# A change to a kernel

A Trainium2 kernel in raw Bass. Each change is traced through the code before it is run; then its result is given, and at the end why.

## The inputs

From the reference program:

~~~python
D_MODEL = 1024
BATCH = 1
SEQ = 2048
DEPTH = 1
SB_HEADS = 8
SB_HEAD_DIM = 64
SB_WIDTH = SB_HEADS * SB_HEAD_DIM
SB_BLOCK = 128
HG_HEADS = 4
HG_HEAD_DIM = 128
HG_WIDTH = HG_HEADS * HG_HEAD_DIM
HG_CHUNK = 64
CONV_WIDTH = 512
CONV_K = 3
N_BRANCH = 3
IN_COLS = 4 * SB_WIDTH + 4 * HG_WIDTH + 4 * CONV_WIDTH + N_BRANCH * D_MODEL
LN_EPS = 1e-5
RMS_EPS = 1e-6
kernel_name = "hybrid_sb_hgrn2_shortconv_deepnorm"
_drawn_inputs = setup_inputs
def setup_inputs(seed: int = 0) -> dict:
    key = jax.random.key(seed)
    ks = jax.random.split(key, 12)
    beta = (8.0 * DEPTH) ** -0.25
    def nrm(k, shape, scale):
        return jax.random.normal(k, shape, jnp.float32) * scale
    return {
        "x": nrm(ks[0], (BATCH, SEQ, D_MODEL), 1.0),
        "c": nrm(ks[1], (BATCH, D_MODEL), 1.0),
        "w_mod": nrm(ks[2], (DEPTH, D_MODEL, 3 * D_MODEL), 0.2 * D_MODEL ** -0.5),
        "b_mod": nrm(ks[3], (DEPTH, 3 * D_MODEL), 0.01),
        "w_in": nrm(ks[4], (DEPTH, D_MODEL, IN_COLS), D_MODEL ** -0.5),
        "conv_w": nrm(ks[5], (DEPTH, CONV_K, CONV_WIDTH), CONV_K ** -0.5),
        "hgrn_norm_w": 1.0 + nrm(ks[6], (DEPTH, HG_HEAD_DIM), 0.02),
        "lower_bounds": nrm(ks[7], (DEPTH, HG_WIDTH), 0.1),
        "w_branch": nrm(ks[8], (DEPTH, N_BRANCH, SB_WIDTH, D_MODEL), beta * SB_WIDTH ** -0.5),
        "w_out": nrm(ks[9], (DEPTH, D_MODEL, D_MODEL), beta * D_MODEL ** -0.5),
        "ln_g": 1.0 + nrm(ks[10], (DEPTH, D_MODEL), 0.02),
        "ln_b": nrm(ks[11], (DEPTH, D_MODEL), 0.02),
    }
def setup_inputs(seed=0):
    import zlib
    import numpy as np
    out = dict(_drawn_inputs(seed))
    spreads = {}
    factors = {'b_mod': 8.0, 'hgrn_norm_w': 8.0, 'ln_g': 2.922, 'ln_b': 2.83}
    for name, (base, spread) in spreads.items():
        noise = np.random.default_rng([zlib.crc32(name.encode()), seed]).standard_normal(out[name].shape)
        drawn = base * np.exp(spread * noise) if base else spread * noise
        out[name] = jnp.asarray(drawn.astype(out[name].dtype))
    for name, factor in factors.items():
        out[name] = (out[name] * factor).astype(out[name].dtype)
    return out
~~~

## The kernel

This version passes the check below. Parts that the changes do not touch are left out, as marked.

~~~python
from contextlib import ExitStack
import concourse.bass as bass
from concourse import mybir
F32 = mybir.dt.float32
F32R = mybir.dt.float32r
ACT = mybir.ActivationFunctionType
ALU = mybir.AluOpType
AX = mybir.AxisListType
P = 128
T = 2048
D = 1024
KD = D // P
TC = 512
NTC = T // TC
W = 512
WB = W // P
IN_COLS = 12 * W + 3 * D
NCB = IN_COLS // P
HEADS, DH = 8, 64
# ... lines 20 to 27 left out
def after(eng, sem, value):
    if isinstance(value, int) and value <= 0:
# ... lines 30 to 32 left out
def reached(eng, sem, count):
    if isinstance(count, int) and count <= 0:
        return
    eng.wait_ge(sem, count + LEAD)
def arrived(eng, sem, count, each=16):
    eng.wait_ge(sem, (count + 1) * each)
def modulation(nc, sem, g, c, w_mod, b_mod, scr):
    with ExitStack() as ctx:
        sb = lambda n, s, d=F32: ctx.enter_context(nc.sbuf_tensor(n, s, d))
        MC = 256
        NM = 3 * D // MC
# ... lines 44 to 65 left out
                    sp.dma_start(gate[:], b_mod[0, 2 * D:3 * D].partition_broadcast(P)).then_inc(b_loaded, 16)
            sp.wait_ge(mod_ready, NM)
            sp.dma_start(scr["gate"], gate[0:1, :]).then_inc(gate_stored, 16)
            sp.wait_ge(gate_stored, 16)
        @block.gpsimd
        def _(pool):
            nc.gpsimd.memset(ident[:], 0.0).then_inc(ident_zero, 1)
            pool.wait_ge(ident_zero, 1)
            nc.gpsimd.affine_select(out=ident[:], in_=ident[:], compare_op=ALU.not_equal, fill=1.0, base=0,
                                    pattern=[[-1, P]], channel_multiplier=1).then_inc(ident_ready, 1)
            pool.wait_ge(ident_ready, 1)
        @block.tensor
        def _(pe):
            pe.wait_ge(c_spread, 1)
            for m in range(NM):
                pe.wait_ge(wm_loaded[m % 3], 16 * (m // 3 + 1))
                if m >= 2:
                    pe.wait_ge(mod_ready, m - 1)
                for k in range(KD):
                    mm = nc.tensor.matmul(ps_mod[m % 2][:], c_rep[:, k, :], wm[m % 3][:, k, :],
                                          start=k == 0, stop=k == KD - 1)
                mm.then_inc(mod_summed, 1)
        @block.vector
        def _(dve):
            dve.wait_ge(c_loaded, 16)
            nc.vector.tensor_copy(c_rep[:], c_col[:].unsqueeze(2).to_broadcast([P, KD, P])).then_inc(c_spread, 1)
            dve.wait_ge(b_loaded, 32)
            for m in range(NM):
                dve.wait_ge(mod_summed, m + 1)
                at = m * MC
                cols = mod[:, at:at + MC] if at < 2 * D else gate[:, at - 2 * D:at - 2 * D + MC]
                nc.vector.scalar_tensor_tensor(cols, ps_mod[m % 2][:], 0.0 if at < D else 1.0, cols,
                                               ALU.add, ALU.add).then_inc(mod_ready, 1)
            dve.wait_ge(mod_ready, NM)
def modulated_input_and_values(nc, sem, g, x, w_in, scr):
    with ExitStack() as ctx:
        sb = lambda n, s, d=F32: ctx.enter_context(nc.sbuf_tensor(n, s, d))
        NT = T // P
        PIECE, RING = 2, 3
        NP = KD // PIECE
        xt = [sb(f"xt{i}", [P, D]) for i in range(2)]
        hm = [sb(f"hm{i}", [P, D]) for i in range(2)]
        stats = sb("stats", [P, 4, 12])
        count = sb("count", [P, 1])
        mv = sb("mv", [P, 4, 2])
        ve, std, rstd = sb("ve", [P, 4]), sb("std", [P, 4]), sb("rstd", [P, 4])
        w_raw = [sb(f"vw_raw{i}", [P, PIECE, W]) for i in range(RING)]
        w_hi = sb("vw_hi", [P, KD, W], F32R)
        w_lo = sb("vw_lo", [P, KD, W], F32R)
        v_hi = [sb(f"v_hi{i}", [P, W], F32R) for i in range(2)]
        v_lo = [sb(f"v_lo{i}", [P, W], F32R) for i in range(2)]
        ps_t = [ctx.enter_context(nc.psum_tensor(f"ps_t{i}", [P, 4, P], F32)) for i in range(4)]
        acc = [ctx.enter_context(nc.psum_tensor(f"v_acc{i}", [P, W], F32)) for i in range(2)]
        x_loaded = [sem(f"x_loaded{i}") for i in range(2)]
        w_loaded = [sem(f"vw_loaded{i}") for i in range(RING)]
        hi_stored = [sem(f"v_hi_stored{i}") for i in range(2)]
        lo_stored = [sem(f"v_lo_stored{i}") for i in range(2)]
        stats_done, mv_done, ve_done, std_done = sem("stats_done"), sem("mv_done"), sem("ve_done"), sem("std_done")
        rstd_done, xhat_done, scaled_done, hm_done = sem("rstd_done"), sem("xhat_done"), sem("scaled_done"), sem("hm_done")
        turned, hi_done, lo_done = sem("turned"), sem("hi_done"), sem("lo_done")
        w_hi_done, w_lo_done, w_used = sem("vw_hi_done"), sem("vw_lo_done"), sem("vw_used")
        acc_done, v_hi_done, v_lo_done = sem("v_acc_done"), sem("v_hi_done"), sem("v_lo_done")
        ident, mod, hT_hi, hT_lo = g["ident"], g["mod"], g["hT_hi"], g["hT_lo"]
        block = ctx.enter_context(nc.Block())
        def load_piece(eng, n):
            if n >= RING:
                reached(eng, w_lo_done, PIECE * (n - RING + 1))
            col, k = (VA if n < NP else IB) * P, n % NP * PIECE
            eng.dma_start(w_raw[n % RING][:], w_in[0, k * P:(k + PIECE) * P, col:col + W].rearrange("(k p) n -> p k n", p=P)
                          ).then_inc(w_loaded[n % RING], 16)
        @block.sync
        def _(sp):
            for s in (*hi_stored, *lo_stored):
                sp.sem_inc(s, 16)
            def load_x(i, u):
                reached(sp, xhat_done, 4 * i + u - 1)
                sp.dma_start(xt[u % 2][:], x[bass.ds((4 * i + u) * P, P), :]).then_inc(x_loaded[u % 2], 16)
            def store_v(i, u):
                reached(sp, v_lo_done, 4 * i + u + 1)
                rows = bass.ds((4 * i + u) * P, P)
# ... lines 146 to 155 stand in the diff
            with sp.Fori(0, 3) as i:
                for u in range(4):
                    load_x(i + 1, u)
                    store_v(i, u)
            for u in range(3):
                store_v(3, u)
            load_piece(sp, 2 * NP - 1)
            store_v(3, 3)
            with sp.Fori(0, NT // 2) as i:
                for u in range(2):
                    reached(sp, v_hi_done, 2 * i + u + 1 + NT)
                    sp.dma_start(scr["i"][bass.ds((2 * i + u) * P, P), :], v_hi[u][:].bitcast(F32)).then_inc(hi_stored[u], 16)
            for u in range(2):
                arrived(sp, hi_stored[u], NT)
                arrived(sp, lo_stored[u], NT // 2)
        @block.gpsimd
        def _(pool):
            for s in (hm_done, w_lo_done):
                pool.sem_inc(s, LEAD)
            def shift(i, u):
                reached(pool, scaled_done, 4 * i + u + 1)
                nc.gpsimd.tensor_tensor(hm[u % 2][:], hm[u % 2][:], mod[:, 0:D], ALU.add).then_inc(hm_done, 1)
            for k in range(KD):
# ... lines 179 to 187 stand in the diff
                    shift(i, u)
        @block.tensor
        def _(pe):
            for s in (turned, acc_done, w_used):
                pe.sem_inc(s, LEAD)
            def turn(i, u):
                reached(pe, hm_done, 4 * i + u + 1)
                reached(pe, lo_done, 2 * (4 * i + u) - 2)
                for half in range(2):
                    for k in range(4):
                        mm = nc.tensor.transpose(ps_t[2 * (u % 2) + half][:, k, :],
                                                 hm[u % 2][:, (4 * half + k) * P:(4 * half + k + 1) * P], ident[:])
                    mm.then_inc(turned, 1)
            def product(n):
                unit, t = divmod(n, NT)
                reached(pe, v_lo_done if n < NT + 2 else v_hi_done, n - 1)
                tok = slice(t * P, (t + 1) * P)
                for k in range(KD):
                    if t == 0:
                        reached(pe, w_lo_done, KD * unit + k + 1)
                    nc.tensor.matmul(acc[n % 2][:], hT_hi[:, k, tok], w_hi[:, k, :], start=k == 0, stop=False)
                    nc.tensor.matmul(acc[n % 2][:], hT_hi[:, k, tok], w_lo[:, k, :], start=False, stop=False)
                    mm = nc.tensor.matmul(acc[n % 2][:], hT_lo[:, k, tok], w_hi[:, k, :], start=False, stop=k == KD - 1)
                    if n == NT - 1 and k < KD - 1:
                        mm.then_inc(w_used, 1)
                mm.then_inc(acc_done, 1)
            turn(0, 0)
            for t in range(NT):
                if t + 1 < NT:
                    turn((t + 1) // 4, (t + 1) % 4)
                reached(pe, lo_done, 2 * (t + 1))
                product(t)
            for t in range(NT):
                product(NT + t)
        @block.scalar
        def _(act):
            for s in (std_done, hi_done, w_hi_done, v_hi_done):
                act.sem_inc(s, LEAD)
            def split_weights(unit, k):
                n = NP * unit + k // PIECE
                if k % PIECE == 0:
                    act.wait_ge(w_loaded[n % RING], 16 * (n // RING + 1))
                if unit:
                    if k < KD - 1:
                        reached(act, w_used, k + 1)
                    else:
                        reached(act, acc_done, NT)
                nc.scalar.activation(w_hi[:, k, :], w_raw[n % RING][:, k % PIECE, :], ACT.Copy).then_inc(w_hi_done, 1)
            def root(i, u):
                reached(act, ve_done, 4 * i + u + 1)
                nc.scalar.activation(std[:, u:u + 1], ve[:, u:u + 1], ACT.Sqrt).then_inc(std_done, 1)
            def high(i, u):
                for half in range(2):
                    reached(act, turned, 2 * (4 * i + u) + half + 1)
                    nc.scalar.activation(hT_hi[:, 4 * half:4 * half + 4, bass.ds((4 * i + u) * P, P)],
                                         ps_t[2 * (u % 2) + half][:], ACT.Copy).then_inc(hi_done, 1)
            def take(i, u):
                reached(act, acc_done, 4 * i + u + 1)
                arrived(act, hi_stored[u % 2], 2 * i + u // 2)
                nc.scalar.activation(v_hi[u % 2][:], acc[u % 2][:], ACT.Copy).then_inc(v_hi_done, 1)
            root(0, 0)
            for k in range(KD):
                split_weights(0, k)
                if k == 1:
                    root(0, 1)
            def steps(i, first=False, last=False):
                for u in range(4):
                    if not (first and u == 0):
                        if u < 3:
                            root(i, u + 1)
                        elif not last:
                            root(i + 1, 0)
                    high(i, u)
                    if u > 0:
                        take(i, u - 1)
                    elif not first:
                        take(i - 1, 3)
            steps(0, first=True)
            with act.Fori(1, 3) as i:
                steps(i)
# ... lines 268 to 277 left out
        def _(dve):
# ... lines 279 to 290 left out
            def normalise(i, u):
# ... lines 292 to 296 left out
                nc.vector.tensor_scalar(hm[u % 2][:], xt[u % 2][:], mv[:, u, 0:1], rstd[:, u:u + 1],
                                        ALU.subtract, ALU.mult).then_inc(xhat_done, 1)
                reached(dve, xhat_done, n + 1)
                nc.vector.tensor_tensor(hm[u % 2][:], hm[u % 2][:], mod[:, D:2 * D], ALU.mult).then_inc(scaled_done, 1)
            def low(i, u):
                for half in range(2):
                    reached(dve, hi_done, 2 * (4 * i + u) + half + 1)
                    at = bass.ds((4 * i + u) * P, P)
                    nc.vector.tensor_tensor(hT_lo[:, 4 * half:4 * half + 4, at], ps_t[2 * (u % 2) + half][:],
                                            hT_hi[:, 4 * half:4 * half + 4, at].bitcast(F32),
                                            ALU.subtract).then_inc(lo_done, 1)
            def take_low(i, u):
                reached(dve, v_hi_done, 4 * i + u + 1)
                arrived(dve, lo_stored[u % 2], 2 * i + u // 2)
                nc.vector.tensor_tensor(v_lo[u % 2][:], acc[u % 2][:], v_hi[u % 2][:].bitcast(F32), ALU.subtract
                                        ).then_inc(v_lo_done, 1)
            def steps(i, first=False, last=False):
                for u in range(4):
# ... lines 315 to 321 left out
                    elif not first:
# ... lines 323 to 325 left out
                    elif not first:
                        take_low(i - 1, u + 2)
            statistics(0, 0)
            steps(0, first=True)
# ... lines 330 to 334 left out
            for k in range(KD):
                reached(dve, w_hi_done, KD + k + 1)
                nc.vector.tensor_tensor(w_lo[:, k, :], w_raw[(NP + k // PIECE) % RING][:, k % PIECE, :],
                                        w_hi[:, k, :].bitcast(F32), ALU.subtract).then_inc(w_lo_done, 1)
            take_low(3, 3)
def project(nc, sem, g, w_in, scr, runs, tag):
    with ExitStack() as ctx:
# ... lines 342 to 435 left out
        def _(pool):
            with pool.Fori(0, TOTAL // 2) as i:
                for u in range(2):
                    pool.wait_ge(w_hi_done, 2 * i + u + 1)
                    nc.gpsimd.tensor_tensor(w_lo[u][:], w_raw[:], w_hi[u][:].bitcast(F32), ALU.subtract
                                            ).then_inc(w_lo_done, 1)
        @block.scalar
        def _(act):
# ... lines 444 to 449 left out
            for r, (cb, blocks, func, then, n0, a0, v0) in enumerate(plan):
# ... lines 451 to 463 left out
                first = 0
                if n0 == 0:
                    pair(0, TOTAL > 2)
                    first = 1
                last = blocks // 2 - 1
                if last > first:
                    with act.Fori(first, last) as i:
                        pair(i, True)
                if last >= first:
                    pair(last, r + 1 < len(plan))
        @block.vector
        def _(dve):
            lo_base = 0
            for r, (cb, blocks, func, then, n0, a0, v0) in enumerate(plan):
                if then is None:
                    continue
                def pair(i):
                    for u in range(2):
                        for tc in range(NTC):
# ... lines 483 to 485 left out
                            if then == "split":
                                after(dve, stored_lo[s], 16 * ((NTC // 2) * (lo_base + 2 * i + u) + tc // 2))
                                nc.vector.tensor_tensor(split_lo[s][:], acc[s][:], split_hi[s][:].bitcast(F32),
                                                        ALU.subtract).then_inc(dve_out, 1)
# ... lines 490 to 501 left out
class WovenColumns:
# ... lines 503 to 526 left out
    def split_high(self, act, n, part):
        if part == 0:
            act.wait_ge(self.w_loaded, 16 * (n + 1))
        reached(act, self.part_done, self.ALL * n - self.PARTS + part + 1 if not (isinstance(n, int) and n == 0) else 0)
        k = slice(part * self.KP, (part + 1) * self.KP)
        self.nc.scalar.activation(self.w_hi[:, k, :], self.w_raw[:, k, :], ACT.Copy).then_inc(self.w_hi_done, 1)
    def split_low(self, pool, n, part):
        reached(pool, self.w_hi_done, self.PARTS * n + part + 1)
        k = slice(part * self.KP, (part + 1) * self.KP)
        self.nc.gpsimd.tensor_tensor(self.w_lo[:, k, :], self.w_raw[:, k, :], self.w_hi[:, k, :].bitcast(F32),
                                     ALU.subtract).then_inc(self.w_lo_done, 1)
# ... lines 538 to 554 left out
    def take_low(self, dve, n, tc):
# ... lines 556 to 558 left out
        self.nc.vector.tensor_tensor(self.out_lo[s][:], self.acc[s][:], self.out[s][:].bitcast(F32), ALU.subtract
# ... lines 560 to 575 left out
def attention_and_gates(nc, sem, g_, w_in, scr):
    with ExitStack() as ctx:
# ... lines 578 to 580 left out
        NB = 3 * KD // HEADS
        SLOTS = NB * WovenColumns.ALL
# ... lines 583 to 615 left out
        def _(sp):
# ... lines 617 to 630 left out
            def load_q(h, g):
                cols, rows = slice(g * TC, (g + 1) * TC), bass.ds(h * DH, DH)
                reached(sp, z_done, NU * h + units_until(g - 1) if g >= 2 else NU * (h - 1) + units_until(g + 3))
                for tile, first, second in ((q_lh, "proj_lo", "proj"), (q_hl, "proj", "proj_lo")):
                    sp.dma_start(tile[g % 2][0:DH, :].bitcast(F32), scr[first][rows, cols]).then_inc(q_loaded[g % 2], 16)
# ... lines 636 to 651 left out
            def head(h, more):
                for n in range(SLOTS + 2):
                    if n % WovenColumns.ALL == 2 and n < SLOTS and (more or n < SLOTS - WovenColumns.ALL):
                        b = NB * h + n // WovenColumns.ALL + 1
                        gates.load(sp, b, (GA + b) * P)
                    if n % 4 == 1 and n >= 5:
                        m = (n - 5) // 4
                        b = NB * h + m // NTC
# ... lines 660 to 684 left out
            for s in gates.stored:
                arrived(sp, s, 2 * NB * HEADS)
        @block.tensor
        def _(pe):
            for s in (z_done, turned, av_done, folded, gates.part_done):
                pe.sem_inc(s, LEAD)
            def scores(h, u):
# ... lines 692 to 696 left out
                for q, first in ((q_hl, True), (q_lh, False)):
                    mm = nc.tensor.matmul(z_ps[u % 2][:, 0:width], q[g % 2][:, b * P:(b + 1) * P],
                                          k_hl[:, j * TC:j * TC + width], start=first, stop=not first)
# ... lines 700 to 724 left out
            with pe.Fori(0, HEADS) as h:
                for n in range(SLOTS):
                    if n < NU:
                        scores(h, n)
                    gates.multiply(pe, NB * h + n // WovenColumns.ALL, n // 4 % NTC, n % 4)
# ... lines 730 to 738 left out
        def _(act):
# ... lines 740 to 764 left out
            def head(h, more):
                for n in range(SLOTS + 1):
                    if n < NU:
                        sigmoids(h, n)
                    if n % 4 == 0 and n >= 4:
                        m = n // 4 - 1
                        gates.take(act, NB * h + m // NTC, m % NTC, ACT.Sigmoid)
                    r = (n - 1) % WovenColumns.ALL - 12
                    if n > 12 and r >= 0 and (more or n < SLOTS - 4):
                        split(NB * h + (n - 1) // WovenColumns.ALL + 1, r)
# ... lines 775 to 783 left out
        def _(dve):
# ... lines 785 to 813 left out
            def low(h, u):
# ... lines 815 to 818 left out
                nc.vector.tensor_tensor(aT_lo[:, 0:n, cols], t_ps[u % 2][:, 0:n, :], aT_hi[:, 0:n, cols].bitcast(F32),
                                        ALU.subtract).then_inc(lo_done, 1)
# ... lines 821 to 834 left out
        def _(pool):
# ... lines 836 to 850 left out
            def head(h, more):
                for n in range(SLOTS + 1):
# ... lines 853 to 855 left out
                    if n > 12 and r >= 0 and (more or n < SLOTS - 4):
                        gates.split_low(pool, NB * h + (n - 1) // WovenColumns.ALL + 1, r)
# ... lines 858 to 866 left out
def hgrn2_and_columns(nc, sem, g_, w_in, scr, lower_bounds, hgrn_norm_w):
    with ExitStack() as ctx:
# ... lines 869 to 931 left out
        def _(sp):
# ... lines 933 to 968 left out
            def chunk(i, split, following, first=False):
                if not first:
# ... lines 971 to 985 left out
            chunk(0, True, (QA + 2) * P, first=True)
# ... lines 987 to 1002 left out
        def _(pool):
# ... lines 1004 to 1020 left out
            def prepare_at(i, u):
# ... lines 1022 to 1032 left out
                nc.gpsimd.tensor_tensor(k[u][:], ones[:].unsqueeze(1).to_broadcast([P, HH, C]), pre[u][:], ALU.subtract
                                        ).then_inc(prepared, 1)
                nc.gpsimd.memset(suf[u][:], 1.0).then_inc(prepared, 1)
            def add_parts(i, u):
                c = 2 * i + u
                for n, H in enumerate(LEVELS):
# ... lines 1039 to 1044 left out
                    if n == 4 and u == 0 and not (isinstance(i, int) and i == 0):
# ... lines 1046 to 1064 left out
        def _(pe):
# ... lines 1066 to 1068 left out
            def multiply(half, n, b, split):
                if b is not None:
                    r = 2 * WovenColumns.PARTS * half + n
                    low = split or (isinstance(b, int) and b == N_SPLIT and r // 4 < 2)
# ... lines 1073 to 1178 left out
        def _(dve):
# ... lines 1180 to 1182 left out
            nc.vector.tensor_tensor(lb[:, 2, :], lb[:, 0, :], lb[:, 0, :], ALU.subtract).then_inc(lb_done, 1)
# ... lines 1184 to 1188 left out
            nc.vector.tensor_tensor(lb[:, 4, :], lb[:, 1, :], lb[:, 1, :], ALU.subtract).then_inc(lb_done, 1)
# ... lines 1190 to 1229 left out
            def front(i, u, b, split, before, before2):
                c = 2 * i + u
                reached(dve, prepared, 2 * (c + 1))
                for n, H in enumerate(LEVELS):
# ... lines 1234 to 1262 left out
                    if n == 2 and before2 is not None:
                        if u == 0 and split:
                            cols.take_low(dve, b, 1)
                        elif u == 1 and (split or (isinstance(b, int) and b == N_SPLIT)):
# ... lines 1267 to 1287 left out
def conv_and_merge(nc, sem, scr, conv_w, w_branch):
    with ExitStack() as ctx:
        sb = lambda n, s, d=F32: ctx.enter_context(nc.sbuf_tensor("m_" + n, s, d))
        s_ = lambda n: sem("m_" + n)
        NB, NM = 3, D // P
# ... lines 1293 to 1295 left out
        w_hi = sb("w_hi", [P, NB * WB, D], F32R)
        w_lo = sb("w_lo", [P, NB * WB, D], F32R)
        y_raw = sb("y_raw", [P, WB, TC])
        y_conv = sb("y_conv", [P, WB, TC])
# ... lines 1300 to 1304 left out
        y_hi = [sb(f"y_hi{b}", [P, WB, TC], F32R) for b in range(NB)]
        y_lo = [sb(f"y_lo{b}", [P, WB, TC], F32R) for b in range(NB)]
# ... lines 1307 to 1311 left out
        y_loaded, y_hi_done, y_lo_done = s_("y_loaded"), s_("y_hi_done"), s_("y_lo_done")
# ... lines 1313 to 1321 left out
        PER = NB * NM
        SUMS = (NB - 1) * NM
        @block.sync
        def _(sp):
            for s in stored:
                sp.sem_inc(s, 16)
            def load_y(tc, b):
                reached(sp, y_lo_done, NB * tc + 1 if b else NB * tc - 1)
# ... lines 1330 to 1349 left out
            def group(tc, first, more):
                for b in range(NB):
                    for m in range(NM):
                        p = NM * b + m
                        if p == 4 and not first:
# ... lines 1355 to 1357 left out
                        if first and p in (5, 7, 9):
# ... lines 1359 to 1380 left out
        def _(pe):
            pe.sem_inc(acc_done, LEAD)
            def product(b, m, k):
                wk, cols = WB * b + k, slice(m * P, (m + 1) * P)
                nc.tensor.matmul(acc[m % 4][:], w_hi[:, wk, cols], y_hi[b][:, k, :], start=k == 0, stop=False)
                nc.tensor.matmul(acc[m % 4][:], w_hi[:, wk, cols], y_lo[b][:, k, :], start=False, stop=False)
                mm = nc.tensor.matmul(acc[m % 4][:], w_lo[:, wk, cols], y_hi[b][:, k, :], start=False, stop=k == WB - 1)
                if k == WB - 1:
                    mm.then_inc(acc_done, 1)
            def group(tc, first):
                for b in range(NB):
                    if not (first and b == 0):
                        reached(pe, y_lo_done, NB * tc + b + 1)
                    else:
                        for k in range(WB):
                            if k < WB - 1:
                                pe.wait_ge(y0_lo_done, k + 1)
                            else:
                                reached(pe, y_lo_done, 1)
                            reached(pe, w_lo_done, k + 1)
                            for m in range(4):
                                product(b, m, k)
                    for m in range(4 if first and b == 0 else 0, NM):
                        reached(pe, gated, PER * tc + NM * b + m - 3)
                        for k in range(WB):
                            if first and m == 0 and b:
                                reached(pe, w_lo_done, WB * b + k + 1)
                            product(b, m, k)
            group(0, True)
            with pe.Fori(1, NTC) as tc:
                group(tc, False)
        @block.scalar
        def _(act):
            for s in (w_hi_done, y_hi_done):
                act.sem_inc(s, LEAD)
            def split_y(tc, b):
                if b < 2:
                    act.wait_ge(y_loaded, (2 * tc + b + 1) * 16)
                else:
                    reached(act, conv_step, CONV_STEPS * WB * (tc + 1))
                reached(act, acc_done, PER * (tc - 1) + NM * (b + 1) if b or not isinstance(tc, int) else 0)
                nc.scalar.activation(y_hi[b][:], (y_raw if b < 2 else y_conv)[:], ACT.Copy
                                     ).then_inc(y_hi_done, 1)
            def split_w(k):
                act.wait_ge(w_loaded[k % RAW], 16 * (k // RAW + 1))
                nc.scalar.activation(w_hi[:, k, :], w_raw[k % RAW][:], ACT.Copy).then_inc(w_hi_done, 1)
            def load_w(k):
                reached(act, w_lo_done, k - RAW + 1)
                nc.scalar.dma_start(w_raw[k % RAW][:], w_branch[0, k // WB, (k % WB) * P:(k % WB + 1) * P, :]
                                    ).then_inc(w_loaded[k % RAW], 16)
            for k in range(RAW):
                load_w(k)
            act.wait_ge(y_loaded, 16)
            for k in range(WB):
                nc.scalar.activation(y_hi[0][:, k, :], y_raw[:, k, :], ACT.Copy
                                     ).then_inc(y0_hi_done if k < WB - 1 else y_hi_done, 1)
                split_w(k)
                load_w(k + RAW)
            for k in range(WB, NB * WB):
                split_w(k)
                if k + RAW < NB * WB:
                    load_w(k + RAW)
                if k == BY_DVE:
                    split_y(0, 1)
            split_y(0, 2)
            with act.Fori(1, NTC) as tc:
                for b in range(NB):
                    split_y(tc, b)
        @block.gpsimd
        def _(pool):
            for s in (w_lo_done, y_lo_done):
                pool.sem_inc(s, LEAD)
            def split_y(n, b):
                reached(pool, y_hi_done, n + 1)
                nc.gpsimd.tensor_tensor(y_lo[b][:], (y_raw if b < 2 else y_conv)[:], y_hi[b][:].bitcast(F32), ALU.subtract
                                        ).then_inc(y_lo_done, 1)
            def conv_gate(tc, k):
                pool.wait_ge(conv_loaded, (WB * tc + k + 1) * 64)
                nc.gpsimd.tensor_tensor(post[:], post[:], z[:], ALU.mult).then_inc(post_done, 1)
            reached(pool, w_lo_done, BY_DVE)
            for k in range(BY_DVE, NB * WB):
                reached(pool, w_hi_done, k + 1)
                nc.gpsimd.tensor_tensor(w_lo[:, k, :], w_raw[k % RAW][:], w_hi[:, k, :].bitcast(F32), ALU.subtract
                                        ).then_inc(w_lo_done, 1)
                if k < BY_DVE + WB:
                    conv_gate(0, k - BY_DVE)
# ... lines 1467 to 1473 stand in the diff
                        conv_gate(tc + 1, k)
            group(0)
            with pool.Fori(1, NTC - 1) as tc:
                group(tc)
            split_y(NB * NTC - 1, 2)
        @block.vector
        def _(dve):
            for s in (gated, summed, conv_step):
                dve.sem_inc(s, LEAD)
            def convolve(tc, k):
                n = WB * tc + k
                done = CONV_STEPS * n
                dve.wait_ge(conv_loaded, (n + 1) * 64)
                reached(dve, conv_step, done)
                nc.vector.tensor_copy(prod[:, 0:TAPS - 1], halo[:, k, :]).then_inc(conv_step, 1)
                nc.vector.tensor_tensor(prod[:, TAPS - 1:], pre[:], u_[:], ALU.mult).then_inc(conv_step, 1)
                reached(dve, conv_step, done + 2)
                nc.vector.tensor_copy(halo[:, k, :], prod[:, TC:]).then_inc(conv_step, 1)
                reached(dve, y_lo_done, NB * tc)
                nc.vector.tensor_scalar(y_conv[:, k, :], prod[:, 0:TC], taps[:, 0, k:k + 1], None, ALU.mult
                                        ).then_inc(conv_step, 1)
                for t in range(1, TAPS):
                    reached(dve, conv_step, done + 3 + t)
                    nc.vector.scalar_tensor_tensor(y_conv[:, k, :], prod[:, t:t + TC], taps[:, t, k:k + 1], y_conv[:, k, :],
                                                   ALU.mult, ALU.add).then_inc(conv_step, 1)
                reached(dve, conv_step, done + 3 + TAPS)
                dve.wait_ge(post_done, n + 1)
                nc.vector.tensor_tensor(y_conv[:, k, :], y_conv[:, k, :], post[:], ALU.mult).then_inc(conv_step, 1)
            def split_w(k):
                reached(dve, w_hi_done, k + 1)
                nc.vector.tensor_tensor(w_lo[:, k, :], w_raw[k % RAW][:], w_hi[:, k, :].bitcast(F32), ALU.subtract
                                        ).then_inc(w_lo_done, 1)
            nc.vector.memset(halo[:], 0.0).then_inc(halo_zero, 1)
            for k in range(WB):
                if k < WB - 1:
                    dve.wait_ge(y0_hi_done, k + 1)
                else:
                    reached(dve, y_hi_done, 1)
                nc.vector.tensor_tensor(y_lo[0][:, k, :], y_raw[:, k, :], y_hi[0][:, k, :].bitcast(F32), ALU.subtract
                                        ).then_inc(y0_lo_done if k < WB - 1 else y_lo_done, 1)
                split_w(k)
            for k in range(WB, BY_DVE):
                split_w(k)
            dve.wait_ge(halo_zero, 1)
            dve.wait_ge(taps_loaded, 16 * TAPS)
            def group(tc, first, more):
                for b in range(NB):
                    for m in range(NM + 1):
                        if m < NM:
                            n = PER * tc + NM * b + m
                            reached(dve, acc_done, n + 1)
                            dve.wait_ge(g_loaded[m % 4], (tc * (PER // 4) + (NM * b + m) // 4 + 1) * 16)
                            if b == 0:
                                if m % HALF == 0:
                                    arrived(dve, stored[m // HALF], tc)
                                nc.vector.tensor_tensor(total[:, m, :], acc[m % 4][:], gate[m % 4][:], ALU.mult
                                                        ).then_inc(gated, 1)
                            else:
                                nc.vector.tensor_tensor(gate[m % 4][:], acc[m % 4][:], gate[m % 4][:], ALU.mult
                                                        ).then_inc(gated, 1)
                        if m > 0 and b > 0:
                            n = PER * tc + NM * b + m - 1
                            reached(dve, gated, n + 1)
                            nc.vector.tensor_tensor(total[:, m - 1, :], total[:, m - 1, :], gate[(m - 1) % 4][:], ALU.add
                                                    ).then_inc(summed, 1)
                        if more and NM * b + m in (11, 15, 19, 23) and m < NM:
# ... lines 1540 to 1545 stand in the diff
            group(NTC - 1, False, False)
def project_out(nc, sem, scr, w_out, ln_g, ln_b, x, out):
    with ExitStack() as ctx:
        sb = lambda n, s, d=F32: ctx.enter_context(nc.sbuf_tensor("o_" + n, s, d))
        s_ = lambda n: sem("o_" + n)
        TG = 256
        NG, HALF = T // TG, D // 2
        w_raw = [sb(f"w_raw{i}", [P, D]) for i in range(2)]
        w_hi = sb("w_hi", [P, KD, D], F32R)
        w_lo = sb("w_lo", [P, KD, D], F32R)
        m_raw = sb("m_raw", [P, KD, TG])
        m_hi = [sb(f"m_hi{i}", [P, KD, TG], F32R) for i in range(2)]
        m_lo = [sb(f"m_lo{i}", [P, KD, TG], F32R) for i in range(2)]
        gate, gam, bet = sb("gate", [P, D]), sb("gam", [P, D]), sb("bet", [P, D])
        xt = [sb(f"xt{i}", [P, D]) for i in range(2)]
        r = [sb(f"r{i}", [P, D]) for i in range(2)]
        o = [sb(f"o{i}", [P, D]) for i in range(2)]
        stats = sb("stats", [P, 12])
        count = sb("count", [P, 1])
        mv = sb("mv", [P, 2])
        small = sb("small", [P, 3])
        acc = [ctx.enter_context(nc.psum_tensor(f"o_acc{i}", [P, HALF], F32)) for i in range(4)]
        par_loaded = s_("par_loaded")
        w_loaded = [s_(f"w_loaded{i}") for i in range(2)]
        m_loaded = s_("m_loaded")
        x_loaded = [s_(f"x_loaded{i}") for i in range(2)]
        stored = [s_(f"stored{i}") for i in range(2)]
        w_hi_done, m_hi_done, m_lo_done = s_("w_hi_done"), s_("m_hi_done"), s_("m_lo_done")
        w_lo_done = [s_("w_lo_even"), s_("w_lo_odd")]
        m0_hi_done, m0_lo_done = s_("m0_hi_done"), s_("m0_lo_done")
        acc_done, scaled, summed, stats_done, mv_done = s_("acc_done"), s_("scaled"), s_("summed"), s_("stats_done"), s_("mv_done")
        ve_done, std_done, rstd_done, xhat_done, gam_done, bet_done = (
            s_(n) for n in ("ve_done", "std_done", "rstd_done", "xhat_done", "gam_done", "bet_done"))
        block = ctx.enter_context(nc.Block())
        @block.sync
        def _(sp):
            for s in (*stored, *x_loaded):
                sp.sem_inc(s, 16)
            def load_m(i):
                reached(sp, m_lo_done, i)
                sp.dma_start(m_raw[:], scr["m"][:, bass.ds(i * TG, TG)].rearrange("(k p) t -> p k t", p=P)
                             ).then_inc(m_loaded, 16)
            def load_x(i, u):
                reached(sp, summed, 2 * (2 * i + u - 1))
                sp.dma_start(xt[u][:], x[bass.ds((2 * i + u) * P, P), :]).then_inc(x_loaded[u], 16)
            load_m(0)
            load_m(1)
            sp.dma_start(gate[:], scr["gate"][0].partition_broadcast(P)).then_inc(par_loaded, 16)
            sp.dma_start(gam[:], ln_g[0].partition_broadcast(P)).then_inc(par_loaded, 16)
            sp.dma_start(bet[:], ln_b[0].partition_broadcast(P)).then_inc(par_loaded, 16)
            load_x(0, 0)
            load_x(0, 1)
            def group(i, more, x_more):
                if more:
                    load_m(i + 2)
                for u in range(2):
                    reached(sp, bet_done, 2 * i + u + 1)
                    sp.dma_start(out[0, bass.ds((2 * i + u) * P, P), :], o[u][:]).then_inc(stored[u], 16)
                    if x_more:
                        load_x(i + 1, u)
            with sp.Fori(0, NG - 2) as i:
                group(i, True, True)
            group(NG - 2, False, True)
            group(NG - 1, False, False)
            for s in stored:
                arrived(sp, s, NG)
        @block.tensor
        def _(pe):
            pe.sem_inc(acc_done, LEAD)
            def group(i, s):
                for u in range(2):
                    for half in range(2):
                        n = 8 * i + 4 * s + 2 * u + half
                        reached(pe, scaled, n - 3)
                        bank = acc[2 * u + half]
                        cols, tok = slice(half * HALF, (half + 1) * HALF), slice(u * P, (u + 1) * P)
                        if u == 0 and half == 0:
                            reached(pe, m_lo_done, 2 * i + s + 1)
                        for k in range(KD):
                            nc.tensor.matmul(bank[:], m_hi[s][:, k, tok], w_hi[:, k, cols], start=k == 0, stop=False)
# ... lines 1626 to 1685 left out
        def _(pool):
            for s in (m_lo_done, bet_done):
                pool.sem_inc(s, LEAD)
            def split_m(i, s):
                reached(pool, m_hi_done, 2 * i + s + 1)
                nc.gpsimd.tensor_tensor(m_lo[s][:], m_raw[:], m_hi[s][:].bitcast(F32), ALU.subtract).then_inc(m_lo_done, 1)
            def shift(i, s):
                for u in range(2):
                    n = 4 * i + 2 * s + u
                    reached(pool, gam_done, n + 1)
                    pool.wait_ge(stored[u], (2 * i + s + 1) * 16)
                    nc.gpsimd.tensor_tensor(o[u][:], r[u][:], bet[:], ALU.add).then_inc(bet_done, 1)
            for k in range(1, KD, 2):
                reached(pool, w_hi_done, k + 1)
                nc.gpsimd.tensor_tensor(w_lo[:, k, :], w_raw[k % 2][:], w_hi[:, k, :].bitcast(F32), ALU.subtract
# ... lines 1701 to 1703 left out
            shift(0, 0)
            split_m(1, 0)
            shift(0, 1)
            with pool.Fori(1, NG // 2 - 1) as i:
                split_m(i, 1)
                shift(i, 0)
                split_m(i + 1, 0)
                shift(i, 1)
            split_m(NG // 2 - 1, 1)
            shift(NG // 2 - 1, 0)
            shift(NG // 2 - 1, 1)
        @block.vector
        def _(dve):
            for s in (scaled, summed, stats_done, mv_done, ve_done, rstd_done, xhat_done, gam_done):
                dve.sem_inc(s, LEAD)
            for k in range(0, KD, 2):
# ... lines 1720 to 1723 left out
                nc.vector.tensor_tensor(m_lo[0][:, k:k + 2, :], m_raw[:, k:k + 2, :], m_hi[0][:, k:k + 2, :].bitcast(F32),
                                        ALU.subtract).then_inc(m0_lo_done if k < KD - 2 else m_lo_done, 1)
                reached(dve, w_hi_done, k + 1)
                nc.vector.tensor_tensor(w_lo[:, k, :], w_raw[k % 2][:], w_hi[:, k, :].bitcast(F32), ALU.subtract
                                        ).then_inc(w_lo_done[0], 1)
            reached(dve, m_hi_done, 2)
            nc.vector.tensor_tensor(m_lo[1][:], m_raw[:], m_hi[1][:].bitcast(F32), ALU.subtract).then_inc(m_lo_done, 1)
            dve.wait_ge(par_loaded, 48)
            with dve.Fori(0, NG) as i:
                for u in range(2):
# ... lines 1734 to 1757 left out
                    nc.vector.tensor_scalar(r[u][:], r[u][:], mv[:, 0:1], small[:, 2:3], ALU.subtract, ALU.mult
# ... lines 1759 to 1804 left out
~~~

## The check

Each version is built for the chip and then run in the instruction-level simulator with its race detector on. The run must end, and the outputs must be finite and agree with the reference within bounds. A version can fail by a data race, a semaphore race, a deadlock, NaN or inf, wrong values, a read of memory that it has not written, or a refusal by the build. The simulator fills memory that was never written with NaN and refuses most reads of bytes that still belong to an earlier tile.

## Change 1, to the kernel above

~~~diff
--- before.py
+++ after.py
@@ -146,10 +146,13 @@
                 sp.dma_start(scr["v_hi"][rows, :], v_hi[u % 2][:].bitcast(F32)).then_inc(hi_stored[u % 2], 16)
                 sp.dma_start(scr["v_lo"][rows, :], v_lo[u % 2][:].bitcast(F32)).then_inc(lo_stored[u % 2], 16)
             load_x(0, 0)
+            load_piece(sp, 0)
             load_x(0, 1)
-            for n in range(NP):
+            for n in range(1, RING):
                 load_piece(sp, n)
             load_x(0, 2)
+            for n in range(RING, NP):
+                load_piece(sp, n)
             load_x(0, 3)
             for n in range(NP, NP + RING):
                 load_piece(sp, n)
@@ -179,9 +182,9 @@
                 reached(pool, w_hi_done, k + 1)
                 nc.gpsimd.tensor_tensor(w_lo[:, k, :], w_raw[k // PIECE % RING][:, k % PIECE, :], w_hi[:, k, :].bitcast(F32),
                                         ALU.subtract).then_inc(w_lo_done, 1)
-                if k == 3:
-                    shift(0, 0)
-            for u in range(1, 4):
+                if k in (1, 5):
+                    shift(0, k // 4)
+            for u in range(2, 4):
                 shift(0, u)
             with pool.Fori(1, 4) as i:
                 for u in range(4):
@@ -1467,7 +1470,10 @@
                 if k == BY_DVE:
                     split_y(1, 1)
             def group(tc):
-                split_y(NB * tc + 2, 2)
+                if isinstance(tc, int) and tc == 0:
+                    reached(pool, y_lo_done, NB)
+                else:
+                    split_y(NB * tc + 2, 2)
                 for b in range(2):
                     split_y(NB * (tc + 1) + b, b)
                     for k in range(2 * b, 2 * b + 2):
@@ -1540,6 +1546,10 @@
                             convolve(tc + 1, (NM * b + m - 11) // 4)
                         if first and NM * b + m in (3, 5, 7, 9) and m < NM:
                             convolve(tc, (NM * b + m - 3) // 2)
+                        if first and b == 1 and m == 4:
+                            reached(dve, y_hi_done, NB)
+                            nc.vector.tensor_tensor(y_lo[2][:], y_conv[:], y_hi[2][:].bitcast(F32), ALU.subtract
+                                                    ).then_inc(y_lo_done, 1)
             group(0, True, True)
             with dve.Fori(1, NTC - 1) as tc:
                 group(tc, False, True)
~~~

### Trace

1. Hunks in diff order.
 - a) SP in `modulated_input_and_values`: piece 0 now goes between `load_x(0, 0)` and `load_x(0, 1)`, pieces 1 and 2 before `load_x(0, 2)`, piece 3 after it. Touches `w_raw[0..2]`, `w_loaded`, `xt`, `x_loaded`.
 - b) Pool, same block: `shift(0, 0)` moves from k=3 to k=1, and `shift(0, 1)` goes in at k=5. The loop after it covers u=2,3. Touches `hm`, `scaled_done`, `hm_done`.
 - c) Pool in `conv_and_merge`: `group(0)` replaces `split_y(2, 2)` by `reached(pool, y_lo_done, NB)`.
 - d) DVE in `conv_and_merge`: in the first group, at b=1 and m=4, it waits `y_hi_done` 3, writes `y_lo[2]` from `y_conv` and `y_hi[2]`, and increments `y_lo_done`.

2. Hunk a, coverage. NP = 8/2 = 4 and RING = 3. The old loop issued pieces 0..3. The new order issues 0, then 1 and 2 from `range(1, RING)`, then 3 from `range(RING, NP)`. Pieces 4, 5 and 6 follow `load_x(0, 3)` as before. Each piece is issued once, with the same slot n % 3.

3. Hunk a, waits. Can SP block something it needs? `load_x(0, 2)` waits `xhat_done` 1. That needs x tiles 0 and 1, `root(0, 0)` (first on ScalarE) and `normalise(0, 0)`, and no weight piece. `load_piece(3)` waits `w_lo_done` 2*(3-3+1) = 2, from Pool k=0 and k=1, which need piece 0 only. ScalarE runs `split_weights(0, 0)`, `split_weights(0, 1)`, then `root(0, 1)`, which waits `ve_done` 2. That needs x tile 1, issued after piece 0, with no wait between. `load_x(0, 3)` waits `xhat_done` 2, which needs `root(0, 1)`, already reachable. Piece 3 overwrites `w_raw[0]` after both of its low halves are done, and those follow the ScalarE reads through `w_hi_done`. `w_loaded[0]` at 16 can only be piece 0, because piece 3 is issued after `w_lo_done` 2. No cycle and no race appears here.

4. Hunk b. At k=1, 1 // 4 = 0; at k=5, 5 // 4 = 1. With u=2,3 the order is 0,1,2,3, so `hm_done` counts the same tiles. Can `shift(0, 1)` at k=5 starve its own source? It waits `scaled_done` 2, from `normalise(0, 1)`. The body of DVE `steps` is partly left out, so take the less favourable order, with `low(0, 0)` before `normalise(0, 1)`. `low(0, 0)` needs `high(0, 0)`, which needs `turn(0, 0)` and ScalarE past k=7. `turn(0, 0)` needs `hm_done` 1, given at k=1. ScalarE at k=6,7 needs piece 3, which needs only `w_lo_done` 2 and `xhat_done` 1. Neither waits for Pool beyond k=1, so no cycle runs through k=5 on the printed waits. `tensor_tensor` on `hm` in SBUF is the same legal instruction as before.

5. Hunk d, operands. `y_lo[2]`, `y_conv` and `y_hi[2]` are SBUF tensors of [P, WB, TC], and DVE may read and write them. The same subtraction on DVE is used for `y_lo[0]`. `y_hi[2]` comes from ScalarE `split_y(0, 2)`, which waits `conv_step` for CONV_STEPS*WB*1, so all of `convolve(0, 0..3)`. Those are called at NM*b+m = 3, 5, 7, 9, and the last is b=1, m=1, ahead of b=1, m=4. The write to `y_hi[2]` is therefore reachable by then and ordered by `y_hi_done` 3.

6. Hunks c and d, owners of `y_lo_done`. Beyond the LEAD that Pool adds, the increments are: number 1 by DVE at k=3 of the opening loop (k<3 goes to `y0_lo_done`); number 2 by Pool `split_y(1, 1)`; number 3 formerly by Pool `split_y(2, 2)`, now by DVE at b=1, m=4; number 4 by Pool `split_y(3, 0)`, which sits after `reached(pool, y_lo_done, NB)`. Could number 3 arrive before number 2 and satisfy PE's wait for 2? DVE at m=4 has first passed `reached(dve, acc_done, 13)`. PE reaches that product only after `reached(pe, y_lo_done, 2)`. That order closes the semaphore-race question.

7. Who waits for count 3 before it is given? PE waits for it at b=2 of group 0. Pool waits at the head of `group(0)`. The remaining waiter is in `convolve`: `reached(dve, y_lo_done, NB * tc)`, which guards `y_conv` before the overwrite for the next group. For `convolve(0, k)` the value is 0 and passes. For `convolve(1, k)` it is 3.

8. When is `convolve(1, 0)` first called? `group(0, True, True)` has more=True, and the line is `if more and NM * b + m in (11, 15, 19, 23) and m < NM`. With NM = 1024/128 = 8, the DVE trips run:
 - b=1, m=1: index 9, `convolve(0, 3)`.
 - b=1, m=2: index 10, nothing.
 - b=1, m=3: index 11, `convolve(1, (11 - 11) // 4)` = `convolve(1, 0)`.
 - b=1, m=4: index 12, the new subtraction, the third increment of `y_lo_done`.
 So `convolve(1, 0)` comes one trip before the new block in DVE's own program.

9. Inside `convolve(1, 0)`, DVE waits for its loads and `conv_step`, issues the copy, product and halo copy, and then meets `reached(dve, y_lo_done, 3)`. At that point the count is at most 2: number 1 from DVE, number 2 from Pool. Can any other engine supply one more? After `split_y(1, 1)` Pool's next increment of this semaphore is `split_y(3, 0)`, behind its own wait for 3. The PE, ScalarE and SP lines printed only wait on it, and the remaining producer is DVE at m=4, behind the wait in the same instruction stream. The Trainium skill's architecture page says each engine has its own stream and the engines meet only through semaphores, so DVE cannot reach m=4 past the unmet wait.

10. Does LEAD loosen this? `reached` waits for count + LEAD, and Pool adds the same LEAD to `y_lo_done` once, so three real increments are required. Nor can DVE stop earlier for good: acc sums up to index 11 need `y_lo_done` 2 and the first eight `w_lo` blocks, none of which wait for count 3. If it did stop earlier, at a gate or conv load, that would also be a stall rather than wrong data.

11. The rest of the machine at that state: Pool sits in `group(0)` at count 3. PE can finish at most the sums that `gated` allows and then stops, at the latest at its b=2 wait for 3. ScalarE may finish `split_y(0, 2)` but in `Fori(1, NTC)` needs further `acc_done`. Nothing resolves the DVE wait.

12. Weighing: hunks a and b hold on the printed lines. Hunks c and d order their data and their semaphore counts properly, but the third `y_lo_done` is placed at index 12 while DVE itself demands it at index 11. The stall depends on program order alone, so it happens on every schedule, before any output is merged. The forecast is a deadlock in `conv_and_merge`, with DVE waiting for its own later increment.

Verdict before the run: it deadlocks (chance of passing: 2 in 100).

### Result

The version deadlocked.

~~~text
DeadlockException: Deadlock detected!
simulate(): machine quiescent with 8 timeline(s) still parked — deadlock:
  Core 0: PL waits for DVE, DVE waits for PL.
  The program has branches, so an instruction said to be still to come may never run.
  Core 0: PL is stuck at I-14142 (EventSemaphore, just before kernel.py:1458): m_y_lo_done (Sem107) is 10 and must be >= 11. DVE I-14353 (TensorTensor, kernel.py:1551) would add 1, but comes 8 instructions after I-14339, where DVE is stuck; 6 more instructions would add to it.
  Core 0: DVE is stuck at I-14339 (TensorScalarPtr, kernel.py:1499): m_y_lo_done (Sem107) is 10 and must be >= 11. PL I-14143 (TensorTensor, kernel.py:1458) would add 1, but comes 1 instruction after I-14142, where PL is stuck; 6 more instructions would add to it.
  Core 0: PE is stuck at I-13525 (EventSemaphore, just before kernel.py:1388): m_y_lo_done (Sem107) is 10 and must be >= 11. PL I-14143 (TensorTensor, kernel.py:1458) would add 1, but comes 1 instruction after I-14142, where PL is stuck; 6 more instructions would add to it.
  Core 0: ACT is stuck at I-14096 (RegisterAlu, just before kernel.py:1425): m_y_loaded (Sem105) is 48 and must be >= 64. SP I-12860 (DMACopy, kernel.py:1333) would add 16, but comes 1 instruction after I-12858, where SP is stuck; 2 more instructions would add to it.
  Core 0: SP is stuck at I-12858 (DMACopy, kernel.py:1346): m_summed (Sem114) is 11 and must be >= 12. DVE I-14351 (TensorTensor, kernel.py:1543) would ad
~~~

## Trying a fix

Steps 8 and 9 found it: DVE stands at I-14339, `m_y_lo_done` 10 of 11, in `convolve(1, 0)`, ahead of its own I-14353. The third increment must precede index 11; index 10 also follows `convolve(0, 3)`. No other printed DVE wait repeats the slip.

~~~diff
--- before.py
+++ after.py
@@ -1547,5 +1547,5 @@
                         if first and NM * b + m in (3, 5, 7, 9) and m < NM:
                             convolve(tc, (NM * b + m - 3) // 2)
-                        if first and b == 1 and m == 4:
+                        if first and b == 1 and m == 2:
                             reached(dve, y_hi_done, NB)
                             nc.vector.tensor_tensor(y_lo[2][:], y_conv[:], y_hi[2][:].bitcast(F32), ALU.subtract
~~~

At index 10 all four `convolve(0, k)` are issued, and `split_y(0, 2)` on ScalarE needs no later DVE work: its `acc_done` count is 0, and the weight halves still to come are Pool's. DVE has passed `acc_done` 11, behind PE's wait for `y_lo_done` 2, so increment 3 stays after increment 2. The new risk is the earlier wait for `y_hi_done` 3, should a left-out line tie ScalarE to later DVE sums; the printed lines show none. Chance of passing: 93 in 100.

The patched version passed the check.

The run confirms the patch under the check; it was not run on a chip. It cures the fault: the guard in `convolve` stays and its third increment now comes first in DVE's stream. The subtraction stays on DVE, but DVE must meet `y_hi_done` 3 two trips earlier than the change planned, so its own gate products at indices 11 and 12, and `convolve(1, 0)`, now stand behind that wait. PE's sums at those indices need only `gated` 8 and 9, which DVE has already given, so they can still run during it. The try was too strict in "must precede index 11": the increment need only precede the call of `convolve(1, 0)`, which stands late in that trip. No run tested hunks a and b alone.

## Why change 1 failed

An increment that an engine supplies itself must precede that engine's own wait for it. Before the change Pool's `split_y(2, 2)` supplied the third `y_lo_done` in another stream, so the guard on `y_conv` for the next group could sit anywhere in DVE's after `convolve(0, 3)`, whose result that `split_y` needs.

A chip would hang too (not run): the Trainium skill's architecture page gives each engine its own instruction stream, joined only by semaphores, and its hang page lists unsatisfiable waits as a cause.

The trace in hindsight. The forecast before the first run was right. Step 8 decided it, with step 9 closing the other producers and step 10 showing that `LEAD` does not loosen the wait.

Step 11 is false where it says ScalarE "in `Fori(1, NTC)` needs further `acc_done`": `split_y(1, 0)` needs 24*0 + 8*1 = 8, already met, and the message has ACT waiting for `m_y_loaded` 64, which is `split_y(1, 1)`. Step 9 is false in "The PE, ScalarE and SP lines printed only wait on it": no printed ScalarE line names `y_lo_done`. Step 12 is false in "before any output is merged": DVE adds into `total` for m - 1 = 0, 1 and 2 at b=1, m=1, 2 and 3 before `convolve(1, 0)`, and `m_summed` at 11 fits three such sums if LEAD is 8; no merged block is complete or stored by then.

The first result confirms PE's stop at its wait for 3. Step 4 rested partly on left-out DVE lines; the failing run got past that block into `conv_and_merge`, and the patched version passed with hunks a and b in it.

To carry over. When a semaphore increment moves from one engine to another, list the new engine's own waits on that semaphore and check, trip by trip, that the increment precedes the first wait that needs it, including waits inside helpers called for the next loop group.
